# Two layer stacks: conv-pool mixing with experts, then attention with product keys

A Trainium2 kernel in raw Bass, and a series of changes to it. Each change is traced through the code, then its result is given.

The kernel runs two loops of `L` layers: the first mixes a gated convolution with pooling and then applies routed experts, and the second applies two kinds of attention and a product-key lookup. The sync queue streams weight tiles into three slots guarded by `w_loaded` and `slot_free`, and the PE multiplies many of them into the PSUM banks `lin[u % LB]`, which the scalar engine empties and returns through `lin_free`. Layer-norm sums are matmuls against `ones` into the one-bank tensor `stat`: `column_sum` waits for `stat_in` from the vector engine and answers with `stat_out`. Most intermediates are areas of `arena` that different phases reuse. Semaphore counts order the engines, and explicit `dve.drain()` calls order dependent vector instructions.

## The inputs

The reference program's inputs, by name, type and shape:

~~~text
x: float32 [1, 256, 1024]
c: float32 [1, 1024]
mixer_norm_g: float32 [2, 1024]
w_ada: float32 [2, 1024, 6144]
b_ada: float32 [2, 6144]
w_in: float32 [2, 1024, 3584]
conv_w: float32 [2, 31, 512]
conv_b: float32 [2, 512]
conv_ln_g: float32 [2, 512]
conv_ln_b: float32 [2, 512]
w_conv_out: float32 [2, 512, 1024]
b_conv_out: float32 [2, 1024]
pool_w: float32 [2, 4, 128, 256]
pool_scale: float32 [2, 1024]
w_out: float32 [2, 1024, 1024]
ffn_norm_g: float32 [2, 1024]
w_router_group: float32 [2, 1024, 4]
b_router_group: float32 [2, 4]
w_router_expert: float32 [2, 1024, 32]
b_router_expert: float32 [2, 32]
w_expert_gate: float32 [2, 32, 1024, 256]
w_expert_up: float32 [2, 32, 1024, 256]
w_expert_down: float32 [2, 32, 256, 1024]
final_norm_g: float32 [1024]
w_in_2: float32 [2, 1024, 3072]
lam_q1_2: float32 [2, 64]
lam_k1_2: float32 [2, 64]
lam_q2_2: float32 [2, 64]
lam_k2_2: float32 [2, 64]
subln_g_2: float32 [2, 128]
w_o_2: float32 [2, 1024, 1024]
ln1_g_2: float32 [2, 1024]
ln1_b_2: float32 [2, 1024]
w_query_2: float32 [2, 1024, 2048]
sub_keys_2: float32 [2, 8, 2, 128, 128]
expert_u_2: float32 [2, 16384, 1024]
expert_v_2: float32 [2, 16384, 1024]
ln2_g_2: float32 [2, 1024]
ln2_b_2: float32 [2, 1024]
~~~

## The kernel

This version passes the check below. Parts that the changes do not touch are left out, as marked.

~~~python
import math
from contextlib import ExitStack
import concourse.bass as bass
import numpy as np
from concourse import mybir
F32 = mybir.dt.float32
BF16 = mybir.dt.bfloat16
F32R = mybir.dt.float32r
U32 = mybir.dt.uint32
ALU = mybir.AluOpType
ACT = mybir.ActivationFunctionType
AX = mybir.AxisListType
P = 128
D = 1024
T = 256
L = 2
KC = D // P
TH = T // P
CK = 31
DCONV = 512
CC = DCONV // P
NG, EPG = 4, 8
NE = NG * EPG
NR = NG + NE
EPS1, EPS2 = 1e-6, 1e-5
HD = 64
DH, SH = 4, 8
PH, PTOP, NK = 8, 16, 128
HP = PH * 2
NSEL = PH * PTOP
ALPHA = (2.0 * L) ** 0.25
NEG = -1.0e30
SLOTS = 3
TILE = 2048
HALF = TILE // 2
IN_T, POOL_T, CONV_T, OUT_T = 14, 1, 2, 4
J_IN = 0
J_POOL = J_IN + IN_T
J_CONV = J_POOL + POOL_T
J_OUT = J_CONV + CONV_T
J_MOE = J_OUT + OUT_T
TILES1 = J_MOE + 3 * NE
MEAN_AT, VAR_AT = 10, 12
IN2_T, WO_T, WQ_T, KEY_T, U_T = 12, 4, 8, 1, NK // 2
VALUE_TILES = (4, 5, 10, 11)
J_WO = IN2_T
J_WQ = J_WO + WO_T
J_KEY = J_WQ + WQ_T
J_U = J_KEY + KEY_T
J_V = J_U + U_T
TILES2 = J_V + U_T
TILES = L * (TILES1 + TILES2)
LIN2_T = IN2_T + WO_T + WQ_T
PAIRS1, PAIRS2 = 3 * NE, LIN2_T + 2 * U_T
ADA_G = 4
ADA_GROUPS = L * 6 * D // 256 // ADA_G
ADA_BUFS = 3
assert TILES1 % SLOTS == 0 and TILES2 % SLOTS == 0
HEAD = 13
G4 = T // 4
LB = 3
UN_POOL, UN_CONV, UN_OUT, UN_ROUT = 14, 18, 22, 26
UNITS1 = 27
UN_WO, UN_WQ, UN_SC, UN_U = 12, 16, 24, 32
# ... lines 65 to 68 left out
def columns(parts):
    at, out = 0, {}
    for name, n in parts:
        out[name] = (at, at + n)
        at += n
    return out, at
COL1, NCOL1 = columns([("norm_g", KC), ("b_ada", 6 * KC), ("conv_w", CC * CK), ("conv_b", CC),
                       ("ln_g", CC), ("ln_b", CC), ("b_out", KC), ("pool_scale", KC), ("ffn_g", KC),
                       ("router_w", KC * NR), ("router_b", NR)])
COL2, NCOL2 = columns([("subln_g", 1), ("keep", 1), ("lambda_init", 1), ("ln1_g", KC), ("ln1_b", KC),
                       ("ln2_g", KC), ("ln2_b", KC), ("lam_q", 2 * HD), ("lam_k", 2 * HD)])
COLC, NCOLC = columns([("final_g", KC), ("c", KC)])
def program(nc, w_ada, wstream, x_in, params1, params2, consts, inv_count, out):
    ctx = ExitStack()
    with ctx:
        def sb(name, shape, dt=F32):
            return ctx.enter_context(nc.sbuf_tensor(name, shape, dt))
        def sem(name):
            return ctx.enter_context(nc.semaphore(name))
# ... lines 88 to 108 left out
        REGION = nc.sbuf_usable_end // 32 * 32 - 4 * 2 * KC * T
        assert nc.sbuf_base <= REGION
        x_parts = nc.alloc_sbuf_tensor_at("x_parts", [P, 2, KC, T], F32R, offset=REGION)
        HOTS = 3
# ... lines 113 to 116 left out
        act_lo = [x_parts[:, 1, b, :] for b in range(2)]
        def par(t, cols, name):
            a, b = cols[name]
            return t[:, a:b]
        def area(at, n):
            return arena[:, at:at + n, :]
        def flat(at, n):
            return arena[:, at:at + n, :].rearrange("p a b -> p (a b)")
        ADA_IN = [flat(32 * b, 32).rearrange("p (j k n) -> p j k n", j=ADA_G, k=KC) for b in range(ADA_BUFS)]
        ADA_SUM = [area(105 + ADA_G * b, ADA_G) for b in range(2)]
        SQ, H = area(0, 8), area(8, 8)
        UA, SG = area(16, 4), area(20, 4)
        GA, GB = area(24, 8), area(32, 8)
        YA, YB, MIX = area(40, 8), area(48, 8), area(56, 8)
        VPAD = flat(64, 5)[:, 0:CC * (T + CK - 1)].rearrange("p (c t) -> p c t", c=CC)
        UP, CV = area(69, 4), area(73, 4)
        PPAD = [flat(77 + 5 * i, 5)[:, 0:CC * (T + 16)].rearrange("p (c t) -> p c t", c=CC) for i in range(4)]
        PLD, INVC, TMP1 = area(97, 4), area(101, 4), area(105, 8)
        MEAN, VAR, RSTD = area(113, 1), area(114, 1), area(115, 1)
        CVN, CVS = area(116, 4), area(120, 4)
        RT = flat(73, 4)
        SGM, EACT, GU = area(77, 2), area(79, 2), area(81, 2)
        DIAG = flat(83, 1).rearrange("p (h t) -> p h t", h=TH)
        CMB = flat(84, 1)[:, 0:TH * NE].rearrange("p (h e) -> p h e", h=TH)
        DQ, DK, SQT, SKT = area(0, 4), area(4, 4), area(8, 4), area(12, 4)
        DV = flat(16, 4).rearrange("p (h n) -> p h n", h=TH)
        SV = flat(20, 4).rearrange("p (h n) -> p h n", h=TH)
        ALIBI = area(24, 8).rearrange("p (h b) t -> p h b t", h=DH)
        SCO = [area(32 + 2 * i, 2) for i in range(2)]
        EXO = [area(36 + 2 * i, 2) for i in range(2)]
        ATT = [area(40 + i, 1) for i in range(2)]
        ATT_T = area(42, 8).rearrange("p (h b) t -> p h b t", h=DH)
        DIFF, DSQ, DRS = area(50, 4), area(54, 4), area(58, 4)
        MIXT = area(62, 8)
        SW = 384
        ZS, NA, L1, LF, WW = (flat(70 + 6 * i, 6).rearrange("p (g t) -> p g t", g=4) for i in range(5))
        MASK = flat(100, 2)[:, 0:SW]
        YC, SQ2, TMP2 = area(0, 8), area(8, 8), area(16, 8)
        MEAN2, VAR2, RSTD2 = area(24, 1), area(25, 1), area(26, 1)
        QT = area(28, 16)
        SC = [flat(112 + 8 * h, 8).rearrange("p (s n) -> p s n", s=HP) for h in range(TH)]
        CAND = area(80, 8)
        WORK = flat(88, 8).rearrange("p (s n) -> p s n", s=HP)
        CWORK = area(88, 8)
        EQS = flat(88, 8).rearrange("p (s a) -> p s a", a=16)
        EQH = flat(88, 8).rearrange("p (h j a) -> p h j a", h=PH, j=16)
        TOPV = flat(96, 1).rearrange("p (s j) -> p s j", s=HP)
        TOPI = flat(97, 1).bitcast(U32).rearrange("p (s j) -> p s j", s=HP)
        TOPF = flat(98, 1).rearrange("p (h q j) -> p h q j", h=PH, q=2)
        BV = flat(99, 1)[:, 0:NSEL].rearrange("p (h j) -> p h j", h=PH)
        BP = flat(100, 1)[:, 0:NSEL].bitcast(U32)
        BPH = BP.rearrange("p (h j) -> p h j", h=PH)
        BA = flat(101, 1)[:, 0:NSEL].bitcast(U32)
        BB = flat(102, 1)[:, 0:NSEL].bitcast(U32)
        BF = flat(103, 1).rearrange("p (q s) -> p q s", q=2)
        BE = flat(104, 1).rearrange("p (t h j) -> p t h j", t=TH, h=PH)
        BS = flat(105, 1)[:, 0:TH * PH].rearrange("p (t h) -> p t h", t=TH)
        picks = flat(106, 3).rearrange("p (q t s) -> p q t s", q=3, t=TH)
        acc = ctx.enter_context(nc.psum_tensor("acc", [P, 4, 512], F32))
        lin = [ctx.enter_context(nc.psum_tensor(f"lin{i}", [P, 512], F32)) for i in range(LB)]
        stat = ctx.enter_context(nc.psum_tensor("stat", [P, 512], F32))
        accT = acc[:, :, :].rearrange("p b (c t) -> p (b c) t", c=2)
        G_PS, U_PS, C_PS = lin[0], lin[1], lin[2]
# ... lines 180 to 197 left out
        lin_free = sem("lin_free")
        stat_in, stat_out = sem("stat_in"), sem("stat_out")
        var_ready, std_ready = sem("var_ready"), sem("std_ready")
        h_ready = sem("h_ready")
        pooled_ready, mixed_ready = sem("pooled_ready"), sem("mixed_ready")
        cvn_ready, cvs_ready = sem("cvn_ready"), sem("cvs_ready")
        h2_ready = sem("h2_ready")
        h2_split, mixt_split, x3_split = sem("h2_split"), sem("mixt_split"), sem("x3_split")
# ... lines 206 to 212 left out
        alibi_made = sem("alibi_made")
        lam_in, lam_exp = sem("lam_in"), sem("lam_exp")
        sc_done, smax_ready, e_ready = sem("sc_done"), sem("smax_ready"), sem("e_ready")
        att_ready, tr_done, tr_out = sem("att_ready"), sem("tr_done"), sem("tr_out")
        dpv_done, dpv_out, dsq_ready, dss_done = sem("dpv_done"), sem("dpv_out"), sem("dsq_ready"), sem("dss_done")
        dvar_ready, dstd_ready = sem("dvar_ready"), sem("dstd_ready")
        z_done, na_ready, l1_ready, lf_ready = sem("z_done"), sem("na_ready"), sem("l1_ready"), sem("lf_ready")
        lat_done, wl_ready, we_ready, ww_ready = sem("lat_done"), sem("wl_ready"), sem("we_ready"), sem("ww_ready")
        spv_done, spv_out = sem("spv_done"), sem("spv_out")
        bl_ready, be_ready = sem("bl_ready"), sem("be_ready")
        routed = sem("routed")
        ptr_done, ptr_out = sem("ptr_done"), sem("ptr_out")
        hot_ready, scaled_hot = sem("hot_ready"), sem("scaled_hot")
        g_done, gated = sem("g_done"), sem("gated")
        v_done, v_out = sem("v_done"), sem("v_out")
        final_ready, stored = sem("final_ready"), sem("stored")
        block = ctx.enter_context(nc.Block())
        @block.sync
        def _(sp):
            sp.dma_start(cst[:, :], consts[:, :]).then_inc(small_loaded, 16)
            with sp.Fori(0, ADA_GROUPS // ADA_BUFS) as i:
                for b in range(ADA_BUFS):
                    sp.wait_ge(ada_free, i * ADA_BUFS + b + 1)
                    for j in range(ADA_G):
                        sp.dma_start(flat(32 * b + KC * j, KC), w_ada[i * (ADA_BUFS * ADA_G) + (b * ADA_G + j)])\
                          .then_inc(ada_loaded[b], 16)
            with sp.Fori(0, TILES // SLOTS) as i:
                for s in range(SLOTS):
                    sp.wait_ge(slot_free[s], i + 1)
                    sp.dma_start(slot[s][:, :], wstream[i * SLOTS + s]).then_inc(w_loaded[s], 16)
        @block.gpsimd
        def _(pool):
# ... lines 245 to 254 left out
            pool.drain().then_inc(consts_made, 1)
            with pool.Fori(0, L) as l:
                pool.wait_ge(layer_end1, l + 1)
                pool.dma_start(par1[:, 0:NCOL1], params1[l]).then_inc(par1_loaded, 16)
                nc.gpsimd.memset(VPAD[:, :, 0:CK - 1], 0.0)
                for q in PPAD:
# ... lines 261 to 287 left out
        def _(pe):
            mm = nc.tensor.matmul
            def loaded(count, j):
                pe.wait_ge(w_loaded[j % SLOTS], (count + j // SLOTS + 1) * 16)
                return slot[j % SLOTS]
            def column_sum(value, src, n):
                pe.wait_ge(stat_in, value)
                for k in range(n):
                    last = mm(stat[:, 0:T], ones[:, :], src[:, k, :], start=(k == 0), stop=(k == n - 1))
                last.then_inc(stat_out, 1)
            def linear(count, j, rhs, unit, base_unit):
                w = loaded(count, j)
                pe.wait_ge(lin_free, base_unit + unit + 1)
                bank = lin[unit % LB]
                wv = w[:, :].rearrange("p (k n) -> p k n", k=KC)
                for n in range(2):
                    for k in range(KC):
                        last = mm(bank[:, n * T:(n + 1) * T], wv[:, k, n * P:(n + 1) * P], rhs[:, k, :],
                                  start=(k == 0), stop=(k == KC - 1))
                last.then_inc(slot_free[j % SLOTS], 1)
# ... lines 308 to 317 left out
            def open_acc():
                for b in range(4):
                    mm(acc[:, b, :], zeros[:, :], zero_row, start=True, stop=False)
            def close_acc(done):
                for b in range(4):
                    last = mm(acc[:, b, :], zeros[:, :], zero_row, start=False, stop=True)
                last.then_inc(done, 1)
            def half_tile(rings, c, j0, pairs, outs, closed, x_low=None, x_first=False):
                pe.wait_ge(hi_ready, pairs * 2 + c + 1)
                hi, lo = w_hi[c % 2], w_lo[c % 2]
                def add(out_, w, x, start, stop):
                    a, b = (x, w) if x_first else (w, x)
                    return mm(out_, a, b, start=start, stop=stop)
                for out_, terms in outs:
                    for i, (cols_, x) in enumerate(terms):
                        add(out_, hi[:, cols_], x[0], start=(closed and i == 0), stop=False)
                if x_low is not None:
                    pe.wait_ge(act_lo_ready, x_low)
                for out_, terms in outs:
# ... lines 337 to 348 left out
            def whole_x(k):
                return slice(k * P, (k + 1) * P), (x_hi[:, k, :], x_lo[:, k, :])
            with pe.Fori(0, ADA_GROUPS // 2) as i:
                for b in range(2):
                    pe.wait_ge(part_sums, i * 2 + b + 1)
                    for n in range(2 * ADA_G):
                        last = mm(acc[:, 0, bass.ds((i * 2 + b) * (2 * ADA_G) + n, 1)],
                                  ADA_SUM[b][:, n // 2, (n % 2) * P:(n % 2 + 1) * P], ones[:, 0:1],
                                  start=True, stop=True)
                    last.then_inc(sums_used, 1)
            with pe.Fori(0, L) as l:
                rings = l * (TILES1 // SLOTS)
                units = l * UNITS1
                column_sum(l * 4 + 1, SQ, KC)
                pe.wait_ge(h_ready, l + 1)
                for j in range(IN_T):
                    linear(rings, J_IN + j, H, j, units)
                    if j == MEAN_AT:
                        column_sum(l * 4 + 2, CV, CC)
                    elif j == VAR_AT:
                        column_sum(l * 4 + 3, SQ, CC)
                pe.wait_ge(pooled_ready, l + 1)
                w = loaded(rings, J_POOL)
                for g in range(CC):
                    pe.wait_ge(lin_free, units + UN_POOL + g + 1)
                    bank = lin[(UN_POOL + g) % LB]
                    for n in range(2):
                        last = mm(bank[:, n * T:(n + 1) * T], w[:, (2 * g + n) * P:(2 * g + n + 1) * P],
                                  PLD[:, g, :], start=True, stop=True)
                    last.then_inc(slot_free[J_POOL % SLOTS] if g == CC - 1 else part_done, 1)
                pe.wait_ge(cvs_ready, l + 1)
                for j in range(CONV_T):
                    w = loaded(rings, J_CONV + j)[:, :].rearrange("p (k n) -> p k n", k=CC)
                    for half in range(2):
                        u = UN_CONV + 2 * j + half
                        pe.wait_ge(lin_free, units + u + 1)
                        for n in range(2):
                            for k in range(CC):
                                m = (2 * half + n) * P
                                last = mm(lin[u % LB][:, n * T:(n + 1) * T], w[:, k, m:m + P], CVS[:, k, :],
                                          start=(k == 0), stop=(k == CC - 1))
                        last.then_inc(slot_free[(J_CONV + j) % SLOTS] if half else part_done, 1)
                pe.wait_ge(mixed_ready, l + 1)
                for j in range(OUT_T):
                    linear(rings, J_OUT + j, MIX, UN_OUT + j, units)
                column_sum(l * 4 + 4, SQ, KC)
                pe.wait_ge(h2_ready, l + 1)
                pe.wait_ge(lin_free, units + UN_ROUT + 1)
                rw = par(par1, COL1, "router_w").rearrange("p (k n) -> p k n", k=KC)
                for th in range(TH):
                    for k in range(KC):
# ... lines 400 to 407 left out
                def expert_in(c, i, e, bank, free):
                    pe.wait_ge(free, e + 1)
                    for n in range(2):
                        half_tile(rings + i, c + n, J_MOE, pairs + i * 3,
                                  [(bank[:, n * T:(n + 1) * T], [whole_x(k) for k in range(KC)])], True)
                def spread_weights(e):
                    pe.wait_ge(diag_ready, e + 1)
                    for th in range(TH):
                        last = mm(C_PS[:, th * P:(th + 1) * P], ones[:, :], DIAG[:, th, :], start=True, stop=True)
                    last.then_inc(up_done, 1)
                def expert_down(c, i, e):
                    pe.wait_ge(eact_ready, e + 2)
                    for half in range(2):
                        outs = [(accT[:, 4 * half + n, :],
                                 [(slice(k * 512 + n * P, k * 512 + (n + 1) * P), (eact[:, 0, k, :], eact[:, 1, k, :]))
                                  for k in range(2)]) for n in range(4)]
                        half_tile(rings + i, c + half, J_MOE, pairs + i * 3, outs, False)
# ... lines 425 to 435 left out
            with pe.Fori(0, L) as l:
# ... lines 437 to 440 left out
                def split_linear(t):
                    for n in range(2):
                        half_tile(rings, 2 * t + n, 0, pairs,
                                  [(lin[t % LB][:, n * T:(n + 1) * T], [whole_x(k) for k in range(KC)])], True)
                def split_values(t):
                    bank = lin[t % LB]
                    mm(bank[:, :], zeros[:, :], zero_row, start=True, stop=False)
                    for a in range(2):
                        outs = [(bank[:, th * T:(th + 1) * T],
                                 [(slice(k * T, (k + 1) * T),
                                   [x_parts[:, q, 4 * a + k, th * P:(th + 1) * P] for q in range(2)])
                                  for k in range(KC // 2)]) for th in range(TH)]
                        half_tile(rings, 2 * t + a, 0, pairs, outs, False, x_first=True)
                    mm(bank[:, :], zeros[:, :], zero_row, start=False, stop=True).then_inc(values_done, 1)
# ... lines 455 to 458 left out
                def scores(d):
                    b, h = divmod(d, DH)
                    if d >= 2:
                        pe.wait_ge(smax_ready, l * 8 + d - 1)
                    for m in range(2):
                        r = slice(m * HD, (m + 1) * HD)
                        last = mm(acc[:, 2 * (d % 2) + m, 0:(b + 1) * P], DQ[r, h, b * P:(b + 1) * P],
                                  DK[r, h, 0:(b + 1) * P], start=True, stop=True)
                    last.then_inc(sc_done, 1)
# ... lines 468 to 539 left out
                def u_tile(j, i):
                    pe.wait_ge(lin_free, units + i * SLOTS + (UN_U + j + 1))
                    for a in range(2):
                        half_tile(rings + i, 2 * j + a, J_U, pairs_u + i * SLOTS,
                                  [(lin[(UN_U + j) % LB][:, a * T:(a + 1) * T], [whole_x(k) for k in range(KC)])], True)
# ... lines 545 to 558 left out
                def gate_group(g, i):
                    n = l * G4 + i * 6 + g
                    pe.wait_ge(scaled_hot, n + 1)
                    for t in range(4):
                        last = mm(acc[:, g % HOTS, t * P:(t + 1) * P], gated_hot[:, g % 2, t, :],
                                  hot[:, g % HOTS, 1, t, :], start=True, stop=True)
                    last.then_inc(g_done, 1)
                with pe.Fori(0, G4 // 6) as i:
                    for g in range(6):
                        gate_group(g, i)
                for g in range(G4 // 6 * 6, G4):
                    gate_group(g, 0)
                pe.wait_ge(gated, l + 1)
                open_acc()
                def v_tile(j, i):
                    for a in range(2):
                        outs = [(accT[:, n, :], [(slice(n * P, (n + 1) * P), (act_hi[a], act_lo[a]))]) for n in range(KC)]
                        half_tile(rings + i, 2 * j + a, J_V, pairs_u + i * SLOTS + U_T, outs, False,
                                  l * (2 * U_T) + i * (2 * SLOTS) + (2 * j + a + 1))
# ... lines 578 to 585 left out
        def _(act):
            A = nc.scalar.activation
            def tile_through(rings, j):
                act.wait_ge(slot_free[j % SLOTS], rings + j // SLOTS + 2)
            def high_part(rings, c, j0, pairs, arena_col=None):
                j = j0 + c // 2
                number = pairs * 2
# ... lines 593 to 603 left out
            def halves_done(number):
                act.wait_ge(half_done, number + 2)
            def unit1(l, u):
                part = {14: 1, 15: 2, 16: 3, UN_CONV: 4, UN_CONV + 2: 5, UN_ROUT: 6}
                if u in part:
                    act.wait_ge(part_done, l * PARTS1 + part[u])
                elif u < UN_POOL:
                    tile_through(l * (TILES1 // SLOTS), J_IN + u)
                elif u < UN_CONV:
                    tile_through(l * (TILES1 // SLOTS), J_POOL)
                elif u < UN_OUT:
                    tile_through(l * (TILES1 // SLOTS), J_CONV + (u - UN_CONV) // 2)
                else:
                    tile_through(l * (TILES1 // SLOTS), J_OUT + u - UN_OUT)
                return lin[u % LB]
            def unit2(l, u):
                count = l * (TILES2 // SLOTS) + L * TILES1 // SLOTS
                if UN_SC <= u < UN_SC + 7:
                    act.wait_ge(part_done, l * PARTS2 + (L * PARTS1 + u - UN_SC + 1))
                elif u in VALUE_TILES:
                    act.wait_ge(values_done, l * len(VALUE_TILES) + VALUE_TILES.index(u) + 1)
                elif u < UN_SC:
                    halves_done(l * (2 * PAIRS2) + (L * 2 * PAIRS1 + 2 * u + 2))
                else:
                    tile_through(count, J_KEY)
                return lin[u % LB]
            def root(value, src, dst):
                act.wait_ge(var_ready, value)
                A(dst, src, ACT.Sqrt).then_inc(std_ready, 1)
            act.sem_inc(lin_free, LB)
            act.sem_inc(silu_done, 1)
            act.wait_ge(small_loaded, 16)
            A(c_act[:, :], par(cst, COLC, "c"), ACT.Silu).then_inc(c_ready, 1)
            with act.Fori(0, L) as l:
                units = l * UNITS1
                root(l * 3 + 1, VAR, RSTD)
                dsts = [UA[:, 0:2], SG[:, 0:2], UA[:, 2:4], SG[:, 2:4], UP[:, 0:2], UP[:, 2:4]]
                dsts += [GA[:, 2 * q:2 * q + 2] for q in range(4)] + [GB[:, 2 * q:2 * q + 2] for q in range(4)]
                for j, dst in enumerate(dsts):
                    func = ACT.Copy if j in (0, 2, 4, 5) else ACT.Sigmoid
                    A(dst, unit1(l, j)[:, :].rearrange("p (c t) -> p c t", c=2), func).then_inc(lin_free, 1)
                    if j == VAR_AT:
                        root(l * 3 + 2, VAR, RSTD)
                        act.wait_ge(cvn_ready, l + 1)
                        g, b = par(par1, COL1, "ln_g"), par(par1, COL1, "ln_b")
                        for k in range(CC):
                            last = A(CVS[:, k], CVN[:, k], ACT.Silu, scale=g[:, k:k + 1], bias=b[:, k:k + 1])
                        last.then_inc(cvs_ready, 1)
                ps = par(par1, COL1, "pool_scale")
                for j in range(4):
                    bank = unit1(l, UN_POOL + j)
                    for n in range(2):
                        last = A(YB[:, 2 * j + n], bank[:, n * T:(n + 1) * T], ACT.Identity,
                                 scale=ps[:, 2 * j + n:2 * j + n + 1])
                    last.then_inc(lin_free, 1)
                bo = par(par1, COL1, "b_out")
                for j in range(4):
                    bank = unit1(l, UN_CONV + j)
                    for n in range(2):
                        last = A(YA[:, 2 * j + n], bank[:, n * T:(n + 1) * T], ACT.Identity,
                                 bias=bo[:, 2 * j + n:2 * j + n + 1])
                    last.then_inc(lin_free, 1)
                for j in range(4):
                    bank = unit1(l, UN_OUT + j)
                    for n in range(2):
                        m = 2 * KC + 2 * j + n
                        last = A(TMP1[:, 2 * j + n], bank[:, n * T:(n + 1) * T], ACT.Identity,
                                 scale=mod[:, m:m + 1])
                    last.then_inc(lin_free, 1)
                root(l * 3 + 3, VAR, RSTD)
                A(RT[:, 0:TH * NR], unit1(l, UN_ROUT)[:, 0:TH * NR], ACT.Copy).then_inc(lin_free, 1)
                rings, pairs = l * (TILES1 // SLOTS), l * PAIRS1
# ... lines 676 to 681 left out
                def expert_silu(e, halves):
                    halves_done(halves)
                    act.wait_ge(eact_ready, l * NE + e + 1)
                    A(SGM, G_PS[:, :].rearrange("p (c t) -> p c t", c=2), ACT.Silu).then_inc(silu_done, 1)
                high_part(rings, 2, J_MOE, pairs)
                high_part(rings, 3, J_MOE, pairs)
                expert_silu(0, pairs * 2 + 2)
                high_part(rings, 4, J_MOE, pairs)
                with act.Fori(0, NE - 1) as i:
                    high_part(rings + i, 5, J_MOE, pairs + i * 3)
                    high_part(rings + i, 6, J_MOE, pairs + i * 3)
# ... lines 693 to 703 left out
            with act.Fori(0, L) as l:
# ... lines 705 to 709 left out
                for j in range(IN2_T):
# ... lines 711 to 716 left out
                    else:
                        dst = {0: DQ, 1: DK, 3: SQT, 4: SKT}[which][:, 2 * half:2 * half + 2]
                    A(dst, bank, ACT.Copy).then_inc(lin_free, 1)
                act.wait_ge(lam_in, l + 1)
                A(lamb[:, 2:4], lamb[:, 0:2], ACT.Exp).then_inc(lam_exp, 1)
                def soft(d):
                    b = d // DH
                    act.wait_ge(smax_ready, l * 8 + d + 1)
                    for m in range(2):
                        last = A(EXO[d % 2][:, m, 0:(b + 1) * P], SCO[d % 2][:, m, 0:(b + 1) * P], ACT.Exp,
                                 bias=rsm[:, 4 * (d % 2) + m:4 * (d % 2) + m + 1],
                                 accum_out=rsm[:, 4 * (d % 2) + 2 + m:4 * (d % 2) + 3 + m])
                    last.then_inc(e_ready, 1)
                def move(d):
                    b, h = divmod(d, DH)
                    act.wait_ge(tr_done, l * 8 + d + 1)
                    A(ATT_T[:, h, 0:b + 1, b * P:(b + 1) * P],
                      lin[d % 2][:, 0:(b + 1) * P].rearrange("p (k q) -> p k q", k=b + 1),
                      ACT.Copy).then_inc(tr_out, 1)
# ... lines 736 to 744 left out
                for w4 in range(2):
# ... lines 746 to 748 left out
                    act.drain()
                    A(L1, NA, ACT.Ln, bias=1.0).then_inc(l1_ready, 1)
                    act.wait_ge(wl_ready, v)
                    A(NA, ZS, ACT.Exp).then_inc(we_ready, 1)
# ... lines 753 to 775 left out
                def gelu(j, i):
                    halves_done(pairs * 2 + i * 6 + (2 * j + 2))
                    A(arena[:, bass.ds(i * 6 + 2 * j, 2), :],
                      lin[(UN_U + j) % LB][:, :].rearrange("p (c t) -> p c t", c=2), ACT.Gelu).then_inc(lin_free, 1)
                def u_steps(i):
                    for s in range(SLOTS):
                        high_part(rings + i, 2 * s + 1, J_U, pairs + i * 3)
                        high_part(rings + i, 2 * s + 2, J_U, pairs + i * 3)
                        gelu(s, i)
# ... lines 785 to 797 left out
                def scale_group(g, i):
                    n = l * G4 + i * 6 + g
                    act.wait_ge(hot_ready, n + 1)
                    act.wait_ge(g_done, n + 1)
                    for t in range(4):
                        last = A(gated_hot[:, g % 2, t, :], hot[:, g % HOTS, 0, t, :], ACT.Identity,
                                 scale=picksT[:, 2, bass.ds(i * 24 + (4 * g + t), 1)])
                    last.then_inc(scaled_hot, 1)
                with act.Fori(0, G4 // 6) as i:
                    for g in range(6):
                        scale_group(g, i)
                for g in range(G4 // 6 * 6, G4):
                    scale_group(g, 0)
                act.wait_ge(gated, l + 1)
                with act.Fori(0, U_T // SLOTS) as i:
                    for c in range(2 * SLOTS):
# ... lines 814 to 823 left out
        def _(dve):
            V = nc.vector
            TT, TS, STT = V.tensor_tensor, V.tensor_scalar, V.scalar_tensor_tensor
            def over(ap, n):
                return ap.to_broadcast([P, n, T])
            def rstd(sum_value, root_value, src_bank, n, eps, var, dst):
                dve.wait_ge(stat_out, sum_value)
                TS(var[:, 0, :], src_bank, 1.0 / n, eps, ALU.mult, ALU.add).then_inc(var_ready, 1)
                dve.wait_ge(std_ready, root_value)
                V.reciprocal(dst[:, 0, :], dst[:, 0, :])
                dve.drain()
            def squares(src, dst):
                TT(dst, src, src, ALU.mult).then_inc(stat_in, 1)
            def modulated(dst, gains, shifts):
                TT(dst, xT[:, :, :], over(RSTD, KC), ALU.mult)
                dve.drain()
                for k in range(KC):
                    if shifts is None:
                        TS(xT[:, k, :], dst[:, k, :], gains[:, k:k + 1], None, ALU.mult)
                    else:
                        TS(dst[:, k, :], dst[:, k, :], gains[:, k:k + 1], shifts[:, k:k + 1], ALU.mult, ALU.add)
            def low_part(c, j, number, arena_col=None):
                dve.wait_ge(hi_ready, number + c + 1)
                if arena_col is not None:
                    TT(act_lo[c % 2].unsqueeze(1), arena[:, bass.ds(arena_col, 1), :], act_hi[c % 2].bitcast(F32).unsqueeze(1),
                       ALU.subtract).then_inc(act_lo_ready, 1)
                dve.wait_ge(half_done, number + c + 1)
                TT(w_lo[c % 2][:, :], slot[j % SLOTS][:, (c % 2) * HALF:(c % 2 + 1) * HALF], w_hi[c % 2][:, :].bitcast(F32),
                   ALU.subtract).then_inc(slot_free[j % SLOTS] if c % 2 else split_ready, 1)
# ... lines 853 to 861 left out
            with dve.Fori(0, ADA_GROUPS // 6) as i:
                for g in range(6):
                    dst = ADA_SUM[g % 2]
                    dve.wait_ge(ada_loaded[g % ADA_BUFS], (i * 2 + g // ADA_BUFS + 1) * (16 * ADA_G))
                    dve.wait_ge(sums_used, i * 6 + g + 1)
                    src = ADA_IN[g % ADA_BUFS]
                    TS(dst, src[:, :, 0, :], c_act[:, 0:1], None, ALU.mult)
                    dve.drain()
                    for k in range(1, KC):
                        STT(dst, src[:, :, k, :], c_act[:, k:k + 1], dst, ALU.mult, ALU.add)
                        if k < KC - 1:
                            dve.drain()
# ... lines 874 to 878 left out
            with dve.Fori(0, L) as l:
                units = l * UNITS1
                def moved(u):
                    dve.wait_ge(lin_free, units + u + 1 + LB)
                squares(xT[:, :, :], SQ)
                rstd(l * 4 + 1, l * 3 + 1, stat[:, 0:T], D, EPS1, VAR, RSTD)
                dve.wait_ge(par1_loaded, l * 16 + 16)
                TT(mod[:, :], mods[:, bass.ds(l * (6 * KC), 6 * KC)], par(par1, COL1, "b_ada"), ALU.add)
                dve.drain()
                for q, name in ((0, "norm_g"), (1, "ffn_g")):
                    s = (3 * q + 1) * KC
                    STT(gain[:, q * KC:(q + 1) * KC], mod[:, s:s + KC], 1.0, par(par1, COL1, name), ALU.add, ALU.mult)
                dve.drain()
                modulated(H, gain[:, 0:KC], mod[:, 0:KC])
                dve.drain().then_inc(h_ready, 1)
                dve.wait_ge(pads_made, l + 1)
                cw = par(par1, COL1, "conv_w").rearrange("p (c k) -> p c k", c=CC)
                cb = par(par1, COL1, "conv_b")
                def tap(dst, c, k):
                    STT(dst[:, c, :], VPAD[:, c, bass.ds(k, T)], cw[:, c, bass.ds(k, 1)], dst[:, c, :], ALU.mult, ALU.add)
                for half in range(2):
                    both = (2 * half, 2 * half + 1)
                    cs = slice(2 * half, 2 * half + 2)
                    moved(2 * half + 1)
                    TT(VPAD[:, cs, CK - 1:], UA[:, cs], SG[:, cs], ALU.mult)
                    dve.drain()
                    for c in both:
                        TS(CV[:, c, :], VPAD[:, c, 0:T], cw[:, c, 0:1], cb[:, c:c + 1], ALU.mult, ALU.add)
                        TS(CVN[:, c, :], VPAD[:, c, 1:1 + T], cw[:, c, 1:2], None, ALU.mult)
                    dve.drain()
                    with dve.Fori(0, (CK - 3) // 4) as k4:
                        for k in (2, 4):
                            for c in both:
                                tap(CV, c, k4 * 4 + k)
                                tap(CVN, c, k4 * 4 + (k + 1))
                            dve.drain()
                    for c in both:
                        tap(CV, c, CK - 1)
                    dve.drain()
                    TT(CV[:, cs], CV[:, cs], CVN[:, cs], ALU.add)
                dve.drain().then_inc(stat_in, 1)
                moved(5)
                V.tensor_copy(PPAD[0][:, :, 16:], UP)
                dve.drain()
                for s in range(4):
                    a, w = PPAD[s % 2 * 2], 1 << s
                    src = PPAD[s]
                    c = slice(s, CC)
                    dst = PPAD[s + 1][:, c, 16:] if s < 3 else PLD[:, c, :]
                    TT(dst, src[:, c, 16:], src[:, c, 16 - w:16 + T - w], ALU.add)
                    dve.drain()
                for s in range(3):
                    TT(PLD[:, s, :], PPAD[s + 1][:, s, 16:], INVC[:, s, :], ALU.mult)
                TT(PLD[:, 3, :], PLD[:, 3, :], INVC[:, 3, :], ALU.mult)
                dve.drain()
                TT(PLD, PLD, UP, ALU.subtract).then_inc(pooled_ready, 1)
                dve.wait_ge(stat_out, l * 4 + 2)
                TS(MEAN[:, 0, :], stat[:, 0:T], 1.0 / DCONV, None, ALU.mult)
                dve.drain()
                TT(CVN, CV, over(MEAN, CC), ALU.subtract)
                dve.drain()
                squares(CVN, SQ[:, 0:CC, :])
                rstd(l * 4 + 3, l * 3 + 2, stat[:, 0:T], DCONV, EPS1, VAR, RSTD)
                TT(CVN, CVN, over(RSTD, CC), ALU.mult).then_inc(cvn_ready, 1)
                for u in range(4):
                    c = slice(2 * u, 2 * u + 2)
                    if u == 0:
                        moved(UN_POOL + 3)
                    TT(YB[:, c], YB[:, c], GB[:, c], ALU.mult)
                    moved(UN_CONV + u)
                    TT(YA[:, c], YA[:, c], GA[:, c], ALU.mult)
                    dve.drain()
                    TT(MIX[:, c], YA[:, c], YB[:, c], ALU.add)
                dve.drain().then_inc(mixed_ready, 1)
                for u in range(4):
                    moved(UN_OUT + u)
                    c = slice(2 * u, 2 * u + 2)
                    TT(xT[:, c, :], xT[:, c, :], TMP1[:, c], ALU.add)
                dve.drain()
                squares(xT[:, :, :], SQ)
                rstd(l * 4 + 4, l * 3 + 3, stat[:, 0:T], D, EPS1, VAR, RSTD)
                modulated(H, gain[:, KC:2 * KC], mod[:, 3 * KC:4 * KC])
                dve.drain().then_inc(h2_ready, 1)
# ... lines 962 to 967 left out
                def r(a, *shape):
                    n = int(np.prod(shape))
                    v = RT[:, a:a + n]
                    if len(shape) == 2:
                        return v.rearrange("p (h n) -> p h n", h=shape[0])
                    if len(shape) == 3:
                        return v.rearrange("p (h g n) -> p h g n", h=shape[0], g=shape[1])
                    return v
# ... lines 976 to 985 left out
                def wide(ap, n):
                    return ap.unsqueeze(2).to_broadcast([P, TH, n])
# ... lines 988 to 1051 left out
                def diagonal(e):
                    for th in range(TH):
                        last = TS(DIAG[:, th, :], ident[:, :], CMB[:, th, bass.ds(e, 1)], None, ALU.mult)
                    last.then_inc(diag_ready, 1)
# ... lines 1056 to 1087 left out
            def split_x(src, chunks):
                V.tensor_copy(x_hi[:, chunks, :], src[:, chunks, :])
                dve.drain()
                return TT(x_lo[:, chunks, :], src[:, chunks, :], x_hi[:, chunks, :].bitcast(F32), ALU.subtract)
            split_x(xT, slice(0, KC)).then_inc(x2_ready, 1)
            def layer_norm(stat_value, root_value, tmp, g, b):
                STT(YC, xT[:, :, :], ALPHA, tmp, ALU.mult, ALU.add).then_inc(stat_in, 1)
                dve.wait_ge(stat_out, stat_value)
                TS(MEAN2[:, 0, :], stat[:, 0:T], 1.0 / D, None, ALU.mult)
# ... lines 1097 to 1106 left out
            with dve.Fori(0, L) as l:
# ... lines 1108 to 1110 left out
                def moved2(u):
                    dve.wait_ge(lin_free, units + u + 1 + LB)
# ... lines 1113 to 1127 left out
                def shifted(d):
# ... lines 1129 to 1137 left out
                    dve.drain()
                    TS(rsm[:, a:a + 2], rsm[:, a:a + 2], -1.0, None, ALU.mult).then_inc(smax_ready, 1)
                def combined(d):
                    b, h = divmod(d, DH)
# ... lines 1142 to 1160 left out
                dve.wait_ge(dss_done, l + 1)
                TS(DRS, accT[:, 4:8, :], 1.0 / (2 * HD), EPS2, ALU.mult, ALU.add).then_inc(dvar_ready, 1)
                dve.wait_ge(dstd_ready, l + 1)
                V.reciprocal(DRS, DRS)
# ... lines 1165 to 1171 left out
                for w4 in range(2):
# ... lines 1173 to 1175 left out
                    dve.drain()
                    STT(NA, ZS, -1.0, ZS, ALU.mult, ALU.min).then_inc(na_ready, 1)
                    dve.wait_ge(l1_ready, v)
                    STT(WW, ZS, 0.0, L1, ALU.min, ALU.subtract)
# ... lines 1180 to 1194 left out
                layer_norm(stat0 + 1, root0 + 1, TMP2, par(par2, COL2, "ln1_g"), par(par2, COL2, "ln1_b"))
                split_x(xT, slice(0, KC)).then_inc(x3_split, 1)
                for c in range(2 * J_WQ + 2, 2 * LIN2_T):
                    low_part(c, c // 2, number)
# ... lines 1199 to 1263 left out
                HEAD_C = HEAD * 6 - 1
# ... lines 1265 to 1285 left out
                def hot_rows(g, i):
                    at = bass.ds(i * 24 + 4 * g, 4)
                    TT(hot[:, g % HOTS], iota[:, :].unsqueeze(1).unsqueeze(1).to_broadcast([P, 2, 4, P]),
                       picksT[:, 0:2, at].unsqueeze(3).to_broadcast([P, 2, 4, P]), ALU.is_equal)\
                        .then_inc(hot_ready, 1)
                def apply_gates(g, i):
                    dve.wait_ge(g_done, l * G4 + i * 6 + g + 3)
                    a = arena[:, :, bass.ds(i * 24 + 4 * g, 4)]
                    TT(a, a, acc[:, g % HOTS, :].rearrange("p (t n) -> p n t", t=4), ALU.mult)
# ... lines 1295 to 1303 left out
                for g in range(G4 // 6 * 6, G4):
                    apply_gates(g, 0)
                    if g + HOTS < G4:
                        hot_rows(g + HOTS, 0)
                dve.drain().then_inc(gated, 1)
                with dve.Fori(0, U_T // SLOTS) as i:
                    for c in range(2 * SLOTS):
# ... lines 1311 to 1315 left out
                dve.drain().then_inc(layer_end2, 1)
                split_x(xT, slice(0, KC)).then_inc(x2_ready, 1)
            dve.drain().then_inc(final_ready, 1)
def rsm_wide(arena):
    return arena[:, 127, 0:2 * HD]
def kernel(**inputs):
# ... lines 1322 to 1325 left out
    def cols(v):
        return v.reshape(-1, P).T
    def rows(v):
        return np.broadcast_to(v.reshape(1, -1), (P, v.size))
    def k_tiles(w, order=None):
        n = w.shape[1] // 256
        t = w.reshape(-1, P, n, 256).transpose(2, 1, 0, 3).reshape(n, P, -1)
        return t if order is None else t[order]
    stream = np.zeros((TILES, P, TILE), f32)
    at = 0
    def put(t):
        nonlocal at
        stream[at:at + t.shape[0], :, 0:t.shape[2]] = t
        at += t.shape[0]
    def halved(t):
        return t.reshape(-1, P, KC, 2, P).transpose(0, 1, 3, 2, 4).reshape(-1, P, TILE)
# ... lines 1342 to 1390 left out
    for name in arrays:
        arrays[name] = np.ascontiguousarray(arrays[name])
        aps[name] = nc.dram_tensor(name, arrays[name].shape, F32, kind="ExternalInput").ap()
    out = nc.dram_tensor("out", (P, KC, T), F32, kind="ExternalOutput").ap()
# ... lines 1395 to 1398 left out
~~~

## The check

Each version is built for the chip and then run in the instruction-level simulator with its race detector on. The run must end, and the outputs must be finite and agree with the reference within bounds. A version can fail by a data race (a PSUM bank conflict among them), a semaphore race, a deadlock, NaN or inf, wrong values, a read of memory that it has not written, or a refusal by the build. The simulator fills memory that was never written with NaN and refuses most reads of bytes that still belong to an earlier tile.

## Change 1, to the kernel above

~~~diff
--- before.py
+++ after.py
@@ -40,7 +40,6 @@
 J_OUT = J_CONV + CONV_T
 J_MOE = J_OUT + OUT_T
 TILES1 = J_MOE + 3 * NE
-MEAN_AT, VAR_AT = 10, 12
 IN2_T, WO_T, WQ_T, KEY_T, U_T = 12, 4, 8, 1, NK // 2
 VALUE_TILES = (4, 5, 10, 11)
 J_WO = IN2_T
@@ -363,10 +362,6 @@
                 pe.wait_ge(h_ready, l + 1)
                 for j in range(IN_T):
                     linear(rings, J_IN + j, H, j, units)
-                    if j == MEAN_AT:
-                        column_sum(l * 4 + 2, CV, CC)
-                    elif j == VAR_AT:
-                        column_sum(l * 4 + 3, SQ, CC)
                 pe.wait_ge(pooled_ready, l + 1)
                 w = loaded(rings, J_POOL)
                 for g in range(CC):
@@ -376,6 +371,8 @@
                         last = mm(bank[:, n * T:(n + 1) * T], w[:, (2 * g + n) * P:(2 * g + n + 1) * P],
                                   PLD[:, g, :], start=True, stop=True)
                     last.then_inc(slot_free[J_POOL % SLOTS] if g == CC - 1 else part_done, 1)
+                column_sum(l * 4 + 2, CV, CC)
+                column_sum(l * 4 + 3, SQ, CC)
                 pe.wait_ge(cvs_ready, l + 1)
                 for j in range(CONV_T):
                     w = loaded(rings, J_CONV + j)[:, :].rearrange("p (k n) -> p k n", k=CC)
@@ -642,13 +639,6 @@
                 for j, dst in enumerate(dsts):
                     func = ACT.Copy if j in (0, 2, 4, 5) else ACT.Sigmoid
                     A(dst, unit1(l, j)[:, :].rearrange("p (c t) -> p c t", c=2), func).then_inc(lin_free, 1)
-                    if j == VAR_AT:
-                        root(l * 3 + 2, VAR, RSTD)
-                        act.wait_ge(cvn_ready, l + 1)
-                        g, b = par(par1, COL1, "ln_g"), par(par1, COL1, "ln_b")
-                        for k in range(CC):
-                            last = A(CVS[:, k], CVN[:, k], ACT.Silu, scale=g[:, k:k + 1], bias=b[:, k:k + 1])
-                        last.then_inc(cvs_ready, 1)
                 ps = par(par1, COL1, "pool_scale")
                 for j in range(4):
                     bank = unit1(l, UN_POOL + j)
@@ -932,6 +922,17 @@
                 TT(PLD[:, 3, :], PLD[:, 3, :], INVC[:, 3, :], ALU.mult)
                 dve.drain()
                 TT(PLD, PLD, UP, ALU.subtract).then_inc(pooled_ready, 1)
+                cw = par(par1, COL1, "conv_w").rearrange("p (c k) -> p c k", c=CC)
+                cb = par(par1, COL1, "conv_b")
+                for c in range(CC):
+                    TS(CV[:, c, :], VPAD[:, c, 0:T], cw[:, c, 0:1], cb[:, c:c + 1], ALU.mult, ALU.add)
+                dve.drain()
+                with dve.Fori(1, CK) as k:
+                    for c in range(CC):
+                        STT(CV[:, c, :], VPAD[:, c, bass.ds(k, T)], cw[:, c, bass.ds(k, 1)], CV[:, c, :],
+                            ALU.mult, ALU.add)
+                    dve.drain()
+                dve.drain().then_inc(stat_in, 1)
                 dve.wait_ge(stat_out, l * 4 + 2)
                 TS(MEAN[:, 0, :], stat[:, 0:T], 1.0 / DCONV, None, ALU.mult)
                 dve.drain()
~~~

The change moves the PE's two layer-norm column sums behind the pool matmuls, removes the mid-loop `root` and `CVS` activations from the scalar engine, and adds a convolution over all of `CV` after `pooled_ready`. Two things are to be checked: whether every count of `std_ready` and `cvs_ready` that is waited for still has a producer, and whether `stat_in` rises exactly once per `column_sum`.

With `l` at 0, the vector engine's `rstd(l * 4 + 3, l * 3 + 2, ...)` waits for `std_ready` at 2, and the PE waits for `cvs_ready` at 1 before the conv units. The deleted block held the layer's second `root` and its `last.then_inc(cvs_ready, 1)`, and the scalar engine now goes from the pool units straight to `unit1(l, UN_CONV + j)`, which needs those conv units. Neither count is reached, so the run could not end. Both waits, however, stand behind the use of `column_sum(l * 4 + 2, CV, CC)`.

`stat_in` now rises five times in the layer for four sums: first squares, old convolution, new convolution, `squares(CVN, ...)`, last squares. The old convolution brings it to 2 before `pooled_ready`. After the pool matmuls the PE finds its threshold of 2 already met and reads `CV`. From `pooled_ready` on, the vector engine is rewriting `CV[:, c, :]` with `TS` and 30 trips of `STT`, which only the third increment covers. Nothing orders that read against those writes: a data race on `CV`, met before either missing count.

Verdict: it fails with a data race.

Result: the version failed with a data race.

~~~text
RaceCondition: Single-core race (core 0)
READ(arena) without proper synchronization with prior op WRITE(arena) which is DVE instruction #276, but this READ is only synchronized with DVE instructions through #251.
Prior Instruction I-6128 : DVE TensorScalarPtr out=[dt.float32@arena_set+18688:[[32768, 128], [1, 256]]] in=[dt.float32@arena_set:R[DVE_tmp_6133][[32768, 128], [1, 256]], dt.float32@par_set:R[DVE_tmp_6139][[540, 128], [1, 1]], dt.float32@arena_set+18688:[[32768, 128], [1, 256]]] op0=AluOpType.mult reverse0=False op1=AluOpType.add reverse1=False apply_transpose=False is_tensor_scalar_addr=False is_scalar_tensor_tensor=True is_tensor_tensor_scan=False negate_second_output=False 
[cut]
~~~

## Change 2, to the kernel above

~~~diff
--- before.py
+++ after.py
@@ -376,6 +376,8 @@
                         last = mm(bank[:, n * T:(n + 1) * T], w[:, (2 * g + n) * P:(2 * g + n + 1) * P],
                                   PLD[:, g, :], start=True, stop=True)
                     last.then_inc(slot_free[J_POOL % SLOTS] if g == CC - 1 else part_done, 1)
+                column_sum(l * 4 + 2, CV, CC)
+                column_sum(l * 4 + 3, SQ, CC)
                 pe.wait_ge(cvs_ready, l + 1)
                 for j in range(CONV_T):
                     w = loaded(rings, J_CONV + j)[:, :].rearrange("p (k n) -> p k n", k=CC)
~~~

The change adds two calls of `column_sum`, over `CV` and `SQ`, after the pool matmuls on the PE, and keeps the two calls inside the input loop. Two things are to be checked: whether the increments of `stat_out` in a layer agree with the `l * 4` thresholds the vector engine waits for, and whether each write of `stat` is ordered against the vector engine's reads of it.

Every `column_sum` ends in `last.then_inc(stat_out, 1)`. With `l` at 0 there is one sum before the input loop, two inside it, the two new ones and `column_sum(l * 4 + 4, SQ, KC)`: six increments, against vector engine thresholds of 1 to 4. The new calls wait for `stat_in` at 2 and 3, which the inner calls already needed, so `stat_out` stands at 5 before the output matmuls.

The new writes of `stat` do follow the read in `rstd(l * 4 + 3, ...)`. Pool unit 16 needs `lin_free` at 17, hence the copy of unit 13, which the scalar engine issues after `root` has waited for that read's `var_ready`.

The next read has no such order. `squares(xT[:, :, :], SQ)` raises `stat_in` to 4 and releases the PE's last sum. The `TS` of `rstd(l * 4 + 4, ...)` asks for `stat_out` at 4, finds 5, and reads `stat` while the PE writes it. `stat` is one 2 KiB bank, and the Trainium skill (PSUM — Partial Sum Buffer) states that two engines there at once collide. The value read could also be the stale convolution sum.

Verdict: it fails with a data race.

Result: the version failed with a data race.

~~~text
PsumBankConflict: PSUM bank conflict (core 0): PE WRITE(stat) and the earlier DVE READ(stat) both use PSUM bank 7, partitions 0-31, and nothing orders them: the earlier instruction is DVE instruction #275 and engine PE is only synchronized with DVE instructions through #274. Two engines may not access one 2048-byte PSUM bank within the same 32-partition quadrant at the same time, reads included and whether or not their bytes overlap (here partitions 0-127 on DVE and 0-127 on PE): the bank is one single-ported RAM per partition and the hardware does not arbitrate. On trn2 the NEFF runs to completion and NRT reports TRAINIUM_NC_ERROR_TYPE_PSUM_COLLISION (NRT_EXEC_COMPLETED_WITH_ERR, code 1004), a colliding read can return corrupted data and a colliding Activation or DVE write is mostly dropped; measured for every pairing of a PE write, an Activation read or write and a DVE read or write in one block, clean across quadrants and across banks. Order the two with a semaphore wait, or put them on different banks. (neuron-cc's scheduler fences such pairs, in a pass concourse does not run; Tile serializes the accesses to each PSUM bank.)
[cut]
~~~

## Change 3, to the kernel above

~~~diff
--- before.py
+++ after.py
@@ -40,7 +40,6 @@
 J_OUT = J_CONV + CONV_T
 J_MOE = J_OUT + OUT_T
 TILES1 = J_MOE + 3 * NE
-MEAN_AT, VAR_AT = 10, 12
 IN2_T, WO_T, WQ_T, KEY_T, U_T = 12, 4, 8, 1, NK // 2
 VALUE_TILES = (4, 5, 10, 11)
 J_WO = IN2_T
@@ -363,10 +362,6 @@
                 pe.wait_ge(h_ready, l + 1)
                 for j in range(IN_T):
                     linear(rings, J_IN + j, H, j, units)
-                    if j == MEAN_AT:
-                        column_sum(l * 4 + 2, CV, CC)
-                    elif j == VAR_AT:
-                        column_sum(l * 4 + 3, SQ, CC)
                 pe.wait_ge(pooled_ready, l + 1)
                 w = loaded(rings, J_POOL)
                 for g in range(CC):
@@ -376,6 +371,8 @@
                         last = mm(bank[:, n * T:(n + 1) * T], w[:, (2 * g + n) * P:(2 * g + n + 1) * P],
                                   PLD[:, g, :], start=True, stop=True)
                     last.then_inc(slot_free[J_POOL % SLOTS] if g == CC - 1 else part_done, 1)
+                column_sum(l * 4 + 2, CV, CC)
+                column_sum(l * 4 + 3, SQ, CC)
                 pe.wait_ge(cvs_ready, l + 1)
                 for j in range(CONV_T):
                     w = loaded(rings, J_CONV + j)[:, :].rearrange("p (k n) -> p k n", k=CC)
@@ -642,13 +639,6 @@
                 for j, dst in enumerate(dsts):
                     func = ACT.Copy if j in (0, 2, 4, 5) else ACT.Sigmoid
                     A(dst, unit1(l, j)[:, :].rearrange("p (c t) -> p c t", c=2), func).then_inc(lin_free, 1)
-                    if j == VAR_AT:
-                        root(l * 3 + 2, VAR, RSTD)
-                        act.wait_ge(cvn_ready, l + 1)
-                        g, b = par(par1, COL1, "ln_g"), par(par1, COL1, "ln_b")
-                        for k in range(CC):
-                            last = A(CVS[:, k], CVN[:, k], ACT.Silu, scale=g[:, k:k + 1], bias=b[:, k:k + 1])
-                        last.then_inc(cvs_ready, 1)
                 ps = par(par1, COL1, "pool_scale")
                 for j in range(4):
                     bank = unit1(l, UN_POOL + j)
@@ -656,6 +646,12 @@
                         last = A(YB[:, 2 * j + n], bank[:, n * T:(n + 1) * T], ACT.Identity,
                                  scale=ps[:, 2 * j + n:2 * j + n + 1])
                     last.then_inc(lin_free, 1)
+                root(l * 3 + 2, VAR, RSTD)
+                act.wait_ge(cvn_ready, l + 1)
+                g, b = par(par1, COL1, "ln_g"), par(par1, COL1, "ln_b")
+                for k in range(CC):
+                    last = A(CVS[:, k], CVN[:, k], ACT.Silu, scale=g[:, k:k + 1], bias=b[:, k:k + 1])
+                last.then_inc(cvs_ready, 1)
                 bo = par(par1, COL1, "b_out")
                 for j in range(4):
                     bank = unit1(l, UN_CONV + j)
~~~

The change moves the two layer-norm column sums on the PE, and `root` with the `CVS` activations on the scalar engine, behind the pool units, leaving the vector engine's code as it was. Two things are to be checked: whether the vector engine reaches `pooled_ready` without needing a sum that now comes later, and whether `CV`, `SQ` and `stat` stay intact until their later readers finish.

The vector engine's code from `h_ready` to `pooled_ready` waits only on `pads_made` and `lin_free`, up to `moved(5)`; its wait for `stat_out` at `l * 4 + 2` stands behind `pooled_ready`. The scalar engine copies units 0 to 17 without meeting `root`, and pool unit 17 needs no copy later than that of unit 14. The PE therefore reaches the sums, where `stat_in` is already 2 for `l` at 0. `stat_out` 2, `stat_in` 3, `stat_out` 3, `var_ready` 2, `std_ready` 2, `cvn_ready` and `cvs_ready` then follow one another, each from an instruction whose own wait the step before has met.

`CV` is complete at the drain that raises `stat_in`. Its area is reused by `RT`, which the scalar engine fills from the router unit, after both sums, since matmuls complete in program order (the Trainium skill, TensorE: Matmul & The Clock Gate). `SQ` is overwritten by `squares(CVN, ...)` only after `stat_out` 2, and by the last squares only after `stat_out` 3. For `stat`, each vector read is followed by a drain and then by the `stat_in` increment that the next sum waits for. All three buffers keep their contents.

Verdict: it passes the check.

Result: the version passed the check.
